# A change to a kernel

A Trainium2 kernel in Tile. Each change is traced through the code before it is run; then its result is given, and at the end why.

## The inputs

From the reference program:

~~~python
D_MODEL = 1024
BATCH = 1
SEQ = 1024
DEPTH = 1
GRID_W = 64
CTX_LEN = 256
EPS = 1e-6
RET_HEADS = 4
RET_QK_DIM = 128
RET_V_DIM = 256
RET_QK_WIDTH = RET_HEADS * RET_QK_DIM
RET_V_WIDTH = RET_HEADS * RET_V_DIM
RET_CHUNK = 128
ROPE_BASE = 10000.0
HY_WIDTH = 512
HY_SHORT = 3
HY_POS_DIM = 33
HY_BANDS = (HY_POS_DIM - 1) // 2
HY_FFN = 64
HY_DECAY_TARGET = 1e-2
HY_FAST_PCT = 0.3
HY_SLOW_PCT = 1.5
N_GROUPS = 4
EXPERTS_PER_GROUP = 8
N_EXPERTS = N_GROUPS * EXPERTS_PER_GROUP
TOP_K = 2
EXPERT_HIDDEN = 512
MOE_BLOCK = 128
IN_WIDTH = 2 * RET_QK_WIDTH + 2 * RET_V_WIDTH + 3 * HY_WIDTH + 2 * D_MODEL
IN_SPLITS = (RET_QK_WIDTH, 2 * RET_QK_WIDTH, 2 * RET_QK_WIDTH + RET_V_WIDTH, 2 * RET_QK_WIDTH + 2 * RET_V_WIDTH, 2 * RET_QK_WIDTH + 2 * RET_V_WIDTH + 3 * HY_WIDTH, 2 * RET_QK_WIDTH + 2 * RET_V_WIDTH + 3 * HY_WIDTH + D_MODEL)
MLA_HEADS = 8
QK_NOPE = 64
QK_ROPE = 32
V_DIM = 64
Q_LORA = 384
KV_LORA = 256
Q_BLOCK = 128
MLA_OUT = MLA_HEADS * V_DIM
def setup_inputs(seed=0):
    out = dict(first_inputs(seed))
    for name, value in second_inputs(seed + 1).items():
        if name != "x":
            out[name + "_2"] = value
    return out
def setup_inputs(seed=0):
    import zlib
    import numpy as np
    out = dict(_drawn_inputs(seed))
    spreads = {}
    factors = {'hy_conv_b': 4.084,
     'hy_ffn_b1': 6.079,
     'hy_ffn_freq': 5.954,
     'hy_ffn_b2': 4.314,
     'router_group_b': 4.868,
     'router_expert_b': 4.748,
     'q_norm_g_2': 8.0,
     'kv_norm_g_2': 4.656,
     'k_k_2': 39.064,
     'k_a_2': 3.049,
     'lnx_g_2': 20.345,
     'lnx_b_2': 44.181,
     'gate_b_2': 6.03,
     'router_group_b_2': 12.191,
     'router_expert_b_2': 16.449,
     'norm_final_g_2': 7.869,
     'norm_ffn_g_2': 5.235}
    for name, (base, spread) in spreads.items():
        noise = np.random.default_rng([zlib.crc32(name.encode()), seed]).standard_normal(out[name].shape)
        drawn = base * np.exp(spread * noise) if base else spread * noise
        out[name] = jnp.asarray(drawn.astype(out[name].dtype))
    for name, factor in factors.items():
        out[name] = (out[name] * factor).astype(out[name].dtype)
    return out
~~~

## The kernel

This version passes the check below. Parts that the changes do not touch are left out, as marked.

~~~python
import math
from contextlib import ExitStack
import numpy as np
import concourse.bass as bass
import concourse.tile as tile
from concourse import mybir
from concourse.masks import make_identity
F32 = mybir.dt.float32
F32R = mybir.dt.float32r
BF = mybir.dt.bfloat16
I32 = mybir.dt.int32
U32 = mybir.dt.uint32
AF = mybir.ActivationFunctionType
OP = mybir.AluOpType
PSUM = bass.MemoryType.PSUM
DRAM = bass.MemoryType.DRAM
P = 128
S = 1024
D = 1024
# ... lines 20 to 23 left out
def dram(t, offset, ap):
    return bass.AP(tensor=t.tensor, offset=t.offset + offset, ap=ap)
class Kern:
    def __init__(self, ctx, tc, I, out, dbg=None):
        self.ctx, self.tc, self.nc, self.I, self.out, self.dbg = ctx, tc, tc.nc, I, out, dbg or {}
        nc = self.nc
        self.const = ctx.enter_context(tc.tile_pool(name="const", bufs=1))
        self.dr = ctx.enter_context(tc.tile_pool(name="dr", bufs=1, space=DRAM))
        self.ident = self.const.tile([P, P], F32, name="ident")
        make_identity(nc, self.ident)
# ... lines 34 to 37 left out
    def split(self, src, hi, lo, lo_eng=None, hi_eng=None):
        nc = self.nc
        if hi_eng is None:
            nc.scalar.activation(hi, src, AF.Copy)
# ... lines 42 to 49 left out
    def load_w(self, pool, parts, kt, raw_bufs=2, bufs=12, half=4, eng=None, tag="", lazy=False, width=512, rpool=None, gain=None):
# ... lines 51 to 62 left out
        def one(i, r):
            with self.tc.high_priority():
# ... lines 65 to 68 left out
                else:
                    nc.scalar.activation(h, r, AF.Copy, scale=gain[:, i:i + 1])
                    nc.vector.scalar_tensor_tensor(l, r, gain[:, i:i + 1], h.bitcast(F32), op0=OP.mult, op1=OP.subtract)
            return h, l
        if lazy:
            return (one(i, r) for i, r in enumerate(raws))
        hl = [one(i, r) for i, r in enumerate(raws)]
        return [x[0] for x in hl], [x[1] for x in hl]
    def columns(self, pool, psum, items, name, eng=None):
# ... lines 78 to 81 left out
        for key, ap in items:
# ... lines 83 to 86 left out
            flat = dram(ap, 0, [[P, rows], [1, P]])
# ... lines 88 to 92 left out
        nc.tensor.transpose(pt[:, :P], st, self.ident)
# ... lines 94 to 96 left out
    def rstd(self, out, ss, n, tmp, eps=EPS):
# ... lines 98 to 101 left out
        nc.vector.reciprocal(out, t)
# ... lines 103 to 106 left out
    def ada_vec(self, pool, psum):
        nc, I = self.nc, self.I
        st = pool.tile([16, P], F32, name="cst", bufs=1)
        nc.sync.dma_start(st[0:8], dram(I["c"], 0, [[P, 8], [1, P]]))
        nc.sync.dma_start(st[8:16], dram(I["c_ctx"], 0, [[P, 8], [1, P]]))
        pt = psum.tile([P, 512], F32, name="pc", tag="pt")
        nc.tensor.transpose(pt[:, :16], st, self.ident[:16, :16])
        self.silu_c = self.const.tile([P, 16], F32, name="silu_c")
        nc.scalar.activation(self.silu_c, pt[:, :16], AF.Silu)
    def ada_part(self, pool, psum, part, name, bufs=4):
# ... lines 117 to 119 left out
        bias = pool.tile([P, 512], F32, name="ada_bias", bufs=1)
        for r in range(4):
            nc.gpsimd.dma_start(bias[32 * r:32 * r + 2], dram(I["ada_b"], part * 2048 + r * 512, [[0, 2], [1, 512]]))
# ... lines 123 to 133 left out
        for r in range(4):
            nc.vector.tensor_tensor(a[32 * r:32 * r + 2], ps[32 * r:32 * r + 2], bias[32 * r:32 * r + 2], OP.add)
        return a
    def rows_T(self, pool, psum, row, ntile, A, B, hi, lo, name):
# ... lines 138 to 142 left out
        for m in range(ntile):
# ... lines 144 to 147 left out
            if m % g == g - 1:
# ... lines 149 to 152 left out
                for k in range(KT):
                    pt = psum.tile([P, 512], F32, name="ptr", tag="pt")
                    for i in range(g):
                        nc.tensor.transpose(pt[:, i * P:(i + 1) * P], xs[m0 + i][:, k * P:(k + 1) * P], self.ident)
                    sl = slice(m0 * P, (m + 1) * P)
                    t = pool.tile([P, 512], F32, name="tT", bufs=2)
                    nc.scalar.activation(t[:, :g * P], pt[:, :g * P], AF.Identity, scale=A[:, k:k + 1], bias=B[:, k:k + 1])
                    self.split(t[:, :g * P], hi[:, k, sl], lo[:, k, sl], hi_eng=nc.vector,
                               lo_eng=nc.gpsimd if k % 2 else None)
    def loaded_rows(self, pool, src, bufs=6, tag="xrow"):
# ... lines 163 to 167 left out
    def mix1_in(self, exz):
# ... lines 169 to 185 left out
        with tc.tile_pool(name="a1", bufs=2) as pool, tc.tile_pool(name="a1t", bufs=2, space=PSUM) as pst, \
# ... lines 187 to 193 left out
            def features(rp, order, one):
                for b0 in range(0, len(order), 4):
                    fs = order[b0:b0 + 4]
                    parts, i = [], 0
                    while i < 4:
                        n = 1
                        while i + n < 4 and fs[i + n] == fs[i] + n:
# ... lines 201 to 204 left out
                    for j, f in enumerate(fs):
                        js = slice(j * P, (j + 1) * P)
                        dst = one(f)
                        for t2 in range(2):
                            ps = psm.tile([P, 512], F32, name="ps")
                            sl = slice(t2 * 512, (t2 + 1) * 512)
# ... lines 211 to 214 left out
            def gate(f):
                bcol = col["g_b"][:, f:f + 1] if f < 8 else col["bT"][:, f - 8:f - 7]
                to = self.gT[f * P:(f + 1) * P] if f < 8 else self.gates[(f - 20) * P:(f - 19) * P]
                def put(ps, sl):
                    t = t512()
                    nc.scalar.activation(t, ps, AF.Silu if f < 8 else AF.Sigmoid, bias=bcol)
                    nc.gpsimd.dma_start(to[:, sl], t)
                return put
            with tc.tile_pool(name="a1r", bufs=2, side="right") as rp, tc.tile_pool(name="fl", bufs=1, side="right") as fp, \
                    tc.tile_pool(name="flm", bufs=2, space=PSUM) as psf:
                with tc.tile_pool(name="a1x", bufs=2) as xp:
# ... lines 226 to 233 left out
                    for j in range(4):
                        nc.tensor.transpose(pt[:, j * P:(j + 1) * P], a0[:, j * P:(j + 1) * P], self.ident)
# ... lines 236 to 247 left out
            with tc.tile_pool(name="a1v", bufs=2) as rp:
# ... lines 249 to 263 left out
                with tc.tile_pool(name="a1h", bufs=2) as hp:
                    x1f, vf = range(12, 16), range(16, 20)
                    x1 = [None]
                    def hy(f):
# ... lines 268 to 271 left out
                        def put(ps, sl):
                            nc.scalar.activation(ut[:, 1 + sl.start:1 + sl.stop], ps, AF.Identity,
                                                 bias=col["bT"][:, c:c + 1])
# ... lines 275 to 287 left out
                            if f in vf:
# ... lines 289 to 291 left out
                                for par in range(2):
                                    pt = pst.tile([P, 512], F32, name="ptz", tag="pt")
                                    for st in range(4):
                                        nc.tensor.transpose(pt[:, st * P:(st + 1) * P],
                                                            acc[:, 256 * st + par:256 * (st + 1):2], self.ident)
# ... lines 297 to 308 left out
    def qkv(self, wp, rp, qp, pst, psm, AB, hh, hl, t512):
# ... lines 310 to 312 left out
        for blk in (2, 3, 0, 1):
# ... lines 314 to 324 left out
            nc.gpsimd.dma_start(bb, dram(b_in, blk * 512, [[0, P], [1, 512]]))
            for m in range(NT + (2 if blk else 0)):
# ... lines 327 to 341 left out
                cosb = rope[:, m, 0, None, :].to_broadcast([P, 4, P])
# ... lines 343 to 347 left out
                for s_ in range(2):
                    for a_ in range(2):
                        nc.gpsimd.tensor_tensor(uv[:, :, a_, s_], tv[:, :, a_, 1 - s_],
                                                sn[:, a_, None, s_].to_broadcast([P, 4, 32]), OP.mult)
# ... lines 352 to 355 left out
                for hd in range(4):
                    nc.tensor.transpose(pt[:, hd * P:(hd + 1) * P], r[:, hd * P:(hd + 1) * P], self.ident)
                rT = t512()
                nc.scalar.activation(rT, pt, AF.Copy)
# ... lines 360 to 379 left out
    def filters(self, outer, psm):
        nc, tc, I = self.nc, self.tc, self.I
        filt = outer.tile([P, 8, 1024], F32, name="filt", bufs=1)
        with tc.tile_pool(name="fg", bufs=2, side="right") as pool:
            one = lambda shape, name: pool.tile(shape, F32, name=name, bufs=1)
            w1, w2, w3 = one([33, 64], "fw1"), one([64, 64], "fw2"), one([64, 1024], "fw3")
            cols = one([64, 8], "fcols")
            feats = one([33, S], "feats")
            nc.gpsimd.dma_start(feats, I["k_feats"])
            nc.gpsimd.dma_start(w1, I["hy_ffn_w1"][0])
            for i, n in enumerate(("hy_ffn_freq", "hy_ffn_b1", "hy_ffn_b2")):
                nc.gpsimd.dma_start(cols[:, i:i + 1], dram(I[n], 0, [[1, 64], [1, 1]]))
            nc.gpsimd.dma_start(w2, I["hy_ffn_w2"][0])
            nc.gpsimd.dma_start(w3, I["hy_ffn_w3"][0])
            tcol, delta = one([P, 8], "tcol"), one([P, 512], "delta")
            nc.gpsimd.dma_start(tcol, I["k_tcol"])
            nc.gpsimd.dma_start(delta, dram(I["k_delta"], 0, [[0, P], [1, 512]]))
            for i in (1, 2):
                nc.vector.tensor_tensor(cols[:, 2 + i:3 + i], cols[:, i:i + 1], cols[:, 0:1], OP.mult)
            hid = [one([64, S], f"hid{i}") for i in range(2)]
            for i in range(2):
                for t2 in range(2):
                    sl = slice(t2 * 512, (t2 + 1) * 512)
# ... lines 403 to 405 left out
            ones = one([P, P], "ones")
            nc.gpsimd.memset(ones, 1.0)
            l1 = [psm.tile([P, 512], F32, name="l1") for d in range(2)]
            for i in range(8):
                dec = pool.tile([P, 512], F32, name="dec")
                nc.scalar.activation(dec, delta, AF.Exp, scale=tcol[:, i:i + 1])
# ... lines 412 to 419 left out
            inv = one([P, 1024], "inv")
            for d in range(2):
                nc.vector.reciprocal(inv[:, d * 512:(d + 1) * 512], l1[d])
# ... lines 423 to 425 left out
    def filters_f(self, filt, psm):
        nc, tc, I = self.nc, self.tc, self.I
        self.Hf = self.scratch("Hf", [4, 512, 512])
        with tc.tile_pool(name="ff", bufs=2, side="right") as pool:
            one = lambda shape, name: pool.tile(shape, F32, name=name, bufs=1)
            for c in range(2):
                E = one([P, 4, 512], "Eev")
                for par in range(2):
# ... lines 434 to 446 left out
                    for f in range(4):
                        if par == 0:
                            nc.scalar.activation(E[:, f], acc[f], AF.Copy, scale=1.0 / 1024)
# ... lines 450 to 455 left out
    def hyena(self, zp, zh, zl, raws, exz, exm):
# ... lines 457 to 460 left out
        with tc.tile_pool(name="hyd", bufs=1) as pool, tc.tile_pool(name="hyp", bufs=1) as pp, tc.tile_pool(name="hym", bufs=8, space=PSUM) as psm:
# ... lines 462 to 473 left out
            with tc.tile_pool(name="hye", bufs=1) as ep:
                T = lambda: ep.tile([P, 512], F32, name="hyt512", bufs=7)
                for fg in ((0, 1), (2,), (3,)):
# ... lines 477 to 486 left out
                    for f in fg:
# ... lines 488 to 493 left out
                        for c in range(2):
                            e = T()
                            nc.scalar.activation(e, EO[f][c], AF.Copy)
# ... lines 497 to 536 left out
            for c in range(4):
                nc.scalar.activation(y1[:, c], ps1[c], AF.Copy)
# ... lines 539 to 555 left out
    def log_sigmoid(self, pool, out, x, n):
        nc = self.nc
        T = lambda nm: pool.tile([P, n], F32, name=nm, bufs=1)
        y, d, s2, p = T("ls_y"), T("ls_d"), T("ls_s2"), T("ls_p")
        nc.scalar.activation(y, x, AF.Abs)
        nc.scalar.activation(y, y, AF.Exp, scale=-1.0)
        nc.vector.tensor_scalar(d, y, 2.0, None, op0=OP.add)
        nc.vector.reciprocal(d, d)
# ... lines 564 to 572 left out
    def decays(self, cp, tp):
        nc, I = self.nc, self.I
        ks = 128.0 ** -0.5
        T = lambda shape, name, dt=F32: tp.tile(shape, dt, name=name)
        dl, lg = T([P, 8], "dl"), T([P, 8], "lg")
        nc.gpsimd.dma_start(dl, dram(I["ret_decay_logit"], 0, [[0, P], [1, 8]]))
# ... lines 579 to 599 left out
        nc.scalar.activation(gc, lg, AF.Exp, scale=128.0)
        Dm = cp.tile([P, 4, P], F32, name="Dm")
        dq = cp.tile([P, 8, P], F32, name="dq")
        for h in range(4):
            nc.vector.tensor_scalar(Dm[:, h], dpos, lg[:, h:h + 1], None, op0=OP.mult)
            nc.vector.scalar_tensor_tensor(Dm[:, h], dneg, lg[:, 4 + h:5 + h], Dm[:, h], op0=OP.mult, op1=OP.add)
            nc.scalar.activation(dq[:, h], rowf, AF.Exp, scale=lg[:, h:h + 1])
            nc.scalar.activation(dq[:, 4 + h], rowb, AF.Exp, scale=lg[:, 4 + h:5 + h])
# ... lines 608 to 610 left out
    def retention(self, pst):
# ... lines 612 to 614 left out
        with tc.tile_pool(name="rtc", bufs=1, side="right") as cp:
            with tc.tile_pool(name="rts", bufs=1, side="right") as tp:
                dk, gc, dq, Dm = self.decays(cp, tp)
            with tc.tile_pool(name="rt", bufs=1, side="right") as pool, \
                    tc.tile_pool(name="rtm", bufs=1, space=PSUM) as psm:
                for h in range(4):
# ... lines 621 to 631 left out
                    def decayed(d, k):
                        kd = pool.tile([P, 4, P], F32, name="kd", bufs=2)[:, :k.shape[1]]
                        nc.scalar.activation(kd, k, AF.Copy, scale=dk[:, 4 * d + h:4 * d + h + 1])
# ... lines 635 to 659 left out
                    for c0 in range(0, NC, 4):
                        qd = pool.tile([P, 2, 4, P], F32, name="qd")
                        for d in range(2):
                            nc.gpsimd.tensor_tensor(qd[:, d], qT[:, c0 * P:(c0 + 4) * P].rearrange("p (c i) -> p c i", c=4),
                                                    dq[:, 4 * d + h, None, :].to_broadcast([P, 4, P]), OP.mult)
# ... lines 665 to 669 left out
                        nc.vector.tensor_tensor(A, pa, Dm[:, h, None, :].to_broadcast([P, 4, P]), OP.mult)
# ... lines 671 to 681 left out
                    for t2 in range(2):
                        cs, sl = slice(4 * t2, 4 * t2 + 4), slice(t2 * 512, (t2 + 1) * 512)
                        nc.gpsimd.tensor_tensor(o[:, cs], o[:, cs], ss[:, 1, cs, None].to_broadcast([P, 4, 256]), OP.mult)
                        for v in range(2):
# ... lines 686 to 689 left out
                            for c in range(4):
                                nc.tensor.transpose(pt[:, c * P:(c + 1) * P], o[:, 4 * t2 + c, v * P:(v + 1) * P], self.ident)
                            nc.vector.tensor_tensor(g, g, pt, OP.mult)
                            nc.gpsimd.dma_start(self.rgT[f * P:(f + 1) * P, sl], g)
    def merge(self, wp, rpool, psm, gates, projs, mixed, tanh=False, order=(0, 1), bufs=12, late=False):
        nc = self.nc
        for b0 in range(0, KT, 4):
            ws = []
            def acts(k0, H, L, src, t2):
                if b0 == 0 and src is not None:
                    sl = slice(t2 * 512, (t2 + 1) * 512)
# ... lines 701 to 721 left out
            for t2 in range(2):
                sl = slice(t2 * 512, (t2 + 1) * 512)
# ... lines 724 to 739 left out
    def mix1(self, exp):
        nc, tc, I = self.nc, self.tc, self.I
        wr = self.wr
        with tc.tile_pool(name="mx", bufs=1, side="right") as mp:
            mixed = mp.tile([P, KT, S], F32, name="mixed")
            with tc.tile_pool(name="mw", bufs=2) as wp, tc.tile_pool(name="mwm", bufs=8, space=PSUM) as psm, \
                    tc.tile_pool(name="mg", bufs=1) as gp, tc.tile_pool(name="mh", bufs=1) as hp:
                hl = [[p.tile([P, kt, S], F32R, name=nm + x) for x in "hl"] for p, nm, kt in ((gp, "rg", 8), (hp, "hy", 4))]
# ... lines 748 to 805 left out
    def scales1(self, pool):
        nc, I = self.nc, self.I
        def row(dst, src):
            nc.gpsimd.dma_start(dst, dram(src, 0, [[0, P], [1, D]]))
            return dst
        one = lambda name: pool.tile([P, D], F32, name=name, bufs=1)
        gt1, sh2 = (row(one(n), self.ada[0, 2 * i:]) for i, n in enumerate(("gt1", "sh2")))
        sc2, self.gt2 = (row(t, self.ada[1, 2 * i:]) for i, t in enumerate((pool.tile([P, D], F32, name="t"), self.const.tile([P, D], F32, name="gt2"))))
        g2 = row(one("g2"), I["norm2_g"])
        nc.vector.scalar_tensor_tensor(g2, sc2, 1.0, g2, op0=OP.add, op1=OP.mult)
        return gt1, g2, sh2
    def scales2(self, pool):
        g2 = pool.tile([P, D], F32, name="g2", bufs=1)
        self.nc.gpsimd.dma_start(g2, dram(self.I["norm_ffn_g_2"], 0, [[0, P], [1, D]]))
        return None, g2, None
    def router_weights(self, pool, sfx):
# ... lines 822 to 824 left out
        for c0, n, nm in ((0, 4, "group"), (4, 32, "expert")):
            nc.gpsimd.dma_start(rw[:, :, c0:c0 + n], I[f"router_{nm}_w{sfx}"][0].rearrange("(k p) n -> p k n", p=P))
            nc.gpsimd.dma_start(rb[:, c0:c0 + n], dram(I[f"router_{nm}_b{sfx}"], 0, [[0, P], [1, n]]))
        return rw, rb
    def logits(self, pool, pst, psm, x, rw):
        nc = self.nc
        xT = pool.tile([P, KT, P], F32, name="uT")
        for h in range(2):
            pt = pst.tile([P, 512], F32, name="pt")
            for k in range(4):
                nc.tensor.transpose(pt[:, k * P:(k + 1) * P], x[:, (4 * h + k) * P:(4 * h + k + 1) * P], self.ident)
            nc.scalar.activation(xT[:, 4 * h:4 * h + 4], pt.rearrange("p (k t) -> p k t", k=4), AF.Copy)
# ... lines 837 to 840 left out
    def router(self, pool, pst, psm, g2, sh2, sfx):
# ... lines 842 to 846 left out
        for k in range(KT):
            nc.tensor.transpose(pc[:, k:k + 1], g2[0:1, k * P:(k + 1) * P], self.ident[0:1, 0:1])
        gc = pool.tile([P, KT], F32, name="gc", bufs=1)
        nc.vector.tensor_copy(gc, pc[:, :KT])
        nc.vector.tensor_tensor(rw, rw, gc[:, :, None].to_broadcast([P, KT, 36]), OP.mult)
# ... lines 852 to 864 left out
    def first_zero(self, pool, hot, d, iota64, n, nm):
        nc = self.nc
        c = pool.tile([P, NT, n], F32, name=nm + "_c", bufs=1)
        i = pool.tile([P, NT], F32, name=nm + "_i", bufs=1)
        at = iota64[:, None, :n].to_broadcast([P, NT, n])
        nc.vector.scalar_tensor_tensor(c, d, 0.0, at, op0=OP.is_equal, op1=OP.mult)
        nc.vector.tensor_reduce(i, c, axis=mybir.AxisListType.X, op=OP.min)
        nc.vector.tensor_tensor(hot, at, i[:, :, None].to_broadcast([P, NT, n]), OP.is_equal)
    def below(self, pool, d, x, n, nm):
        mx = pool.tile([P, NT], F32, name=nm + "_m", bufs=1)
        self.nc.vector.tensor_reduce(mx, x, axis=mybir.AxisListType.X, op=OP.max)
        self.nc.vector.tensor_tensor(d, x, mx[:, :, None].to_broadcast([P, NT, n]), OP.subtract)
    def softmax(self, pool, out, d, n, nm):
        nc = self.nc
        z = pool.tile([P, NT], F32, name=nm + "_z", bufs=1)
        nc.scalar.activation(out, d, AF.Exp)
        nc.vector.tensor_reduce(z, out, axis=mybir.AxisListType.X, op=OP.add)
        nc.vector.reciprocal(z, z)
        nc.vector.tensor_tensor(out, out, z[:, :, None].to_broadcast([P, NT, n]), OP.mult)
# ... lines 884 to 910 left out
    def route(self, pool, psm, sfx, first, twin):
        nc = self.nc
        AX = mybir.AxisListType.X
        T = lambda s, k, dt=F32: pool.tile(s, dt, name="r_" + k, bufs=1)
# ... lines 915 to 923 left out
        nc.vector.tensor_tensor(se, L[:, :, 4:36].rearrange("p m (g e) -> p m g e", g=4),
                                gh[:, :, :, None].to_broadcast([P, NT, 4, 8]), OP.mult)
# ... lines 926 to 929 left out
        for k in range(2):
            self.first_zero(pool, eh[:, k], d[k], iota64, 8, "r_ef")
            nc.vector.tensor_tensor(hot[:, k], gh[:, :, :, None].to_broadcast([P, NT, 4, 8]),
                                    eh[:, k, :, None, :].to_broadcast([P, NT, 4, 8]), OP.mult)
# ... lines 934 to 948 left out
        nc.vector.tensor_tensor(cmp, tot[:, :32, None].to_broadcast([P, 32, 7]),
                                over[:, None].to_broadcast([P, 32, 7]), OP.is_gt)
# ... lines 951 to 980 left out
        wide = lambda x: x[:, None].to_broadcast([P, NT, 32])
# ... lines 982 to 986 left out
        def picked(name, per, scale, op, by):
            big, x, out = T([P, 2, NT, 32], "big"), T([P, 2, NT], name), T([P, 2, NT], name + "i", I32)
            nc.vector.tensor_tensor(big, hv, per[:, None].to_broadcast([P, 2, NT, 32]), OP.mult)
            nc.vector.tensor_reduce(x, big, axis=AX, op=OP.add)
            nc.vector.tensor_scalar(out, x, scale, None, op0=OP.mult)
# ... lines 992 to 997 left out
        for k in range(2):
            ks = slice(k * NT, (k + 1) * NT)
            nc.vector.tensor_tensor(sh[:, ks], iota[:, None].to_broadcast([P, NT, P]),
                                    slot[:, ks, None].to_broadcast([P, NT, P]), OP.is_equal)
            nc.vector.tensor_tensor(h48[:, ks], iota[:, None, :NB].to_broadcast([P, NT, NB]),
                                    blk[:, ks, None].to_broadcast([P, NT, NB]), OP.is_equal)
            nc.vector.tensor_tensor(bt[:, k, :, 0], h48[:, ks], m8[:, :, None].to_broadcast([P, NT, NB]), OP.mult)
# ... lines 1005 to 1012 left out
        nc.scalar.activation(fr[:, 1], ps[:, NB:2 * NB], AF.Copy)
# ... lines 1014 to 1018 left out
        if twin:
            nc.vector.scalar_tensor_tensor(oi[:, 0], place, part, num, op0=OP.is_equal, op1=OP.mult)
            nc.vector.tensor_reduce(col[:, 0:1], oi[:, 0], axis=AX, op=OP.add)
            nc.tensor.transpose(pc[0:1, 0:P], col[:, 0:1], self.ident)
# ... lines 1023 to 1026 left out
        nc.tensor.transpose(pc[0:1, P:2 * P], col[:, 1:2], self.ident)
# ... lines 1028 to 1034 left out
        nc.vector.tensor_tensor(te, eh, ep[:, None].to_broadcast([P, 2, NT, 8]), OP.mult)
        nc.vector.tensor_reduce(top, te, axis=AX, op=OP.add)
        nc.vector.tensor_tensor(den, top[:, 0], top[:, 1], OP.add)
        nc.vector.reciprocal(den, den)
        nc.vector.tensor_tensor(den, den, pst, OP.mult)
        nc.vector.tensor_tensor(wgt, top, den[:, None].to_broadcast([P, 2, NT]), OP.mult)
        w3, bw = T([P, 3, 2, NT], "w3", BF), T([P, 2, NT, 3, NB], "bt", BF)
        for j in range(3):
# ... lines 1043 to 1045 left out
            for k in range(2):
                nc.vector.tensor_tensor(bw[:, k, :, j], h48[:, k * NT:(k + 1) * NT],
                                        w3[:, j, k, :, None].to_broadcast([P, NT, NB]), OP.mult)
# ... lines 1049 to 1053 left out
    def expert_rows(self, pool, pst, ids):
# ... lines 1055 to 1059 left out
        for h in range(2):
            pt = pst.tile([P, 512], F32, name="pt")
            for k in range(4):
                nc.tensor.transpose(pt[:, k * P:(k + 1) * P], xg[:, (4 * h + k) * P:(4 * h + k + 1) * P], self.ident)
# ... lines 1064 to 1066 left out
    def expert(self, pool, wpool, pst, psm, blocks, dst, H, w13, w2, gt, engs=(None,) * 3, end=False):
        nc = self.nc
        hk = H // P
        def hidden(hp):
# ... lines 1071 to 1075 left out
            for k in range(hk):
                nc.tensor.transpose(pt[:, k * P:(k + 1) * P], s[:, k * P:(k + 1) * P], self.ident)
# ... lines 1078 to 1097 left out
        for (sh, sl), (_, ids, wgt) in zip(hid, blocks):
            y = pool.tile([P, D], F32, name="y", bufs=3)
            for b in range(2):
                bs = slice(b * 512, (b + 1) * 512)
                py = psm.tile([P, 512], F32, name="py", bufs=2)
# ... lines 1103 to 1108 left out
                nc.scalar.activation(y[:, bs], py, AF.Copy, scale=wgt)
# ... lines 1110 to 1143 left out
    def moe(self, sfx, H, gt, dst, first, twins, wside, rside):
# ... lines 1145 to 1147 left out
        with tc.tile_pool(name="mw" + sfx, bufs=1, side=wside) as wpool:
# ... lines 1149 to 1151 left out
            with tc.tile_pool(name="me" + sfx, bufs=2) as pool, tc.tile_pool(name="met" + sfx, bufs=2, space=PSUM) as pst, \
# ... lines 1153 to 1160 left out
                one = list(range(first)) + list(range(first + len(twins), 32))
                turns = []
                for t in range(32):
                    j = twins.index(t) if t in twins else None
                    turns.append([one.pop(0)] if j is None else [first + j, 32 + j])
# ... lines 1166 to 1191 left out
    def gain_row(self, pool, name):
        g = pool.tile([P, D], F32, name="gain", bufs=1)
        self.nc.gpsimd.dma_start(g, dram(self.I[name], 0, [[0, P], [1, D]]))
        return g
    def mix2(self, exm, exp):
        nc, tc, I = self.nc, self.tc, self.I
        wr = exm.enter_context(tc.tile_pool(name="wr2", bufs=2, side="right"))
        with tc.tile_pool(name="nx", bufs=1) as mp:
            mixed = mp.tile([P, KT, S], F32, name="mixed")
            with tc.tile_pool(name="nr", bufs=1, side="right") as rp, tc.tile_pool(name="nw", bufs=2, side="right") as wp, \
                    tc.tile_pool(name="ng", bufs=1) as gp, tc.tile_pool(name="nwm", bufs=6, space=PSUM) as psm:
                (rh, rl), (oh, ol) = [[p.tile([P, 4, S], F32R, name=nm + x) for x in "hl"] for nm, p in (("r", rp), ("o", gp))]
                self.merge(wp, wr, psm, self.gates2, [(I["w_br_rwkv_2"][0], 4, rh, rl, self.rwT),
                                                      (I["w_br_mla_2"][0], 4, oh, ol, self.oT)],
# ... lines 1206 to 1229 left out
    def rows2(self, pool, psum, hi, lo):
        nc = self.nc
        g = self.gt2
        nc.sync.dma_start(g, dram(self.I["final_norm_g"], 0, [[0, P], [1, D]]))
        for m in range(NT):
# ... lines 1235 to 1247 left out
            nc.vector.tensor_scalar(dg, self.ident, ss[:, 3:4], None, op0=OP.mult)
# ... lines 1249 to 1255 left out
    def mix2_in(self, ex, exm):
# ... lines 1257 to 1264 left out
        with tc.tile_pool(name="c1", bufs=2) as pool:
            hh = pool.tile([P, KT, S], F32R, name="hh", bufs=1)
            hl = pool.tile([P, KT, S], F32R, name="hl", bufs=1)
            with tc.tile_pool(name="c1t", bufs=2, space=PSUM) as pst, tc.tile_pool(name="c1m", bufs=4, space=PSUM) as psm:
                col = self.col2
                with tc.tile_pool(name="c1w", bufs=2) as wp:
# ... lines 1271 to 1275 left out
                    with tc.tile_pool(name="c1q", bufs=2) as qp:
                        rope = qp.tile([P, NT, 2, 32], F32, name="rope2", bufs=1)
                        nc.gpsimd.dma_start(rope, I["k_rope2"].rearrange("(m p) a d -> p m a d", p=P))
                        def rot(dst, src, m, nh, w):
                            d_, s_ = dst[:, :, w - 32:], src
                            tmp = qp.tile([P, 8, 32], F32, name="rtmp")[:, :nh]
                            nc.vector.tensor_tensor(tmp[:, :, 0:16], s_[:, :, 16:32],
                                                    rope[:, m, None, 1, 0:16].to_broadcast([P, nh, 16]), OP.mult)
                            nc.vector.tensor_tensor(tmp[:, :, 16:32], s_[:, :, 0:16],
                                                    rope[:, m, None, 1, 16:32].to_broadcast([P, nh, 16]), OP.mult)
                            nc.vector.tensor_tensor(d_, s_, rope[:, m, None, 0].to_broadcast([P, nh, 32]), OP.mult)
# ... lines 1287 to 1290 left out
                        for blk in range(2):
# ... lines 1292 to 1298 left out
                            for m in range(NT):
# ... lines 1300 to 1310 left out
                                if m % 4 == 3:
# ... lines 1312 to 1316 left out
                                    for k in range(n):
                                        pt = pst.tile([P, 512], F32, name="ptz", tag="pt")
                                        for i in range(4):
                                            nc.tensor.transpose(pt[:, i * P:(i + 1) * P], zz[m - 3 + i][:, k * P:(k + 1) * P],
                                                                self.ident)
                                        t = t512()
                                        nc.scalar.activation(t, pt, AF.Copy, scale=gain[:, k:k + 1])
                                        self.split(t, H[:, k, ts], L[:, k, ts])
                        wuq = [self.load_w(wp, [I["w_uq_2"][0][:, b * 384:(b + 1) * 384]], 3, bufs=10, half=2) for b in range(2)]
                        for m in range(NT):
                            sl = slice(m * P, (m + 1) * P)
                            q = qp.tile([P, 8, 96], F32, name="qk")
                            for b in range(2):
# ... lines 1330 to 1334 left out
                                nc.scalar.activation(qb[:, :, :64], pv[:, :, :64], AF.Copy)
# ... lines 1336 to 1338 left out
                        for m in range(NT):
# ... lines 1340 to 1342 left out
                            for b in range(2):
# ... lines 1344 to 1347 left out
                                nc.scalar.activation(kk[:, 4 * b:4 * b + 4, :64], pv[:, :, :64], AF.Copy)
                                nc.scalar.activation(vv[:, 4 * b:4 * b + 4], pv[:, :, 64:], AF.Copy)
                            nc.vector.tensor_copy(kk[:, :, 64:], krope[:, m, None].to_broadcast([P, 8, 32]))
# ... lines 1351 to 1366 left out
    def feat_in(self, wp, psm, hh, hl, fs, width=4):
        nc, tc, I, col = self.nc, self.tc, self.I, self.col2
        w_in = I["w_in_2"][0]
        with ExitStack() as ex:
# ... lines 1371 to 1380 left out
            while i0 < len(fs):
                n = 1
                while n < width and i0 + n < len(fs) and fs[i0 + n] == fs[i0] + n:
# ... lines 1384 to 1387 left out
                for j in range(n):
# ... lines 1389 to 1394 left out
                    for t2 in range(2):
                        ps = psm.tile([P, 512], F32, name="ps")
                        sl = slice(t2 * 512, (t2 + 1) * 512)
                        for k in range(KT):
                            self.mm3(ps, wh[k][:, js], wl[k][:, js], hh[:, k, sl], hl[:, k, sl], k == 0, k == KT - 1)
                        if rk:
                            nc.scalar.activation(zt[:, 1 + t2 * 512:1 + (t2 + 1) * 512], ps, AF.Copy)
                        else:
                            t = fp.tile([P, 512], F32, name="t512", bufs=3)
                            nc.scalar.activation(t, ps, AF.Tanh, scale=0.5, bias=gb[:, f - 15:f - 14])
                            nc.gpsimd.dma_start(self.gates2[(f - 15) * P:(f - 14) * P, sl], t)
                    if rk:
                        o = t1k()[:, :S]
                        nc.vector.tensor_scalar(o, zt[:, 1:S + 1], mid[:, f:f + 1], None, op0=OP.mult)
                        nc.vector.scalar_tensor_tensor(o, zt[:, 0:S], col["mu_prev"][:, f:f + 1], o, op0=OP.mult, op1=OP.add)
                        nc.vector.scalar_tensor_tensor(o, zt[:, 2:S + 2], col["mu_next"][:, f:f + 1], o, op0=OP.mult, op1=OP.add)
                        dst = self.rkk[f // 4, f % 4 * P:(f % 4 + 1) * P] if f < 8 else self.zs[f * P:(f + 1) * P]
                        nc.gpsimd.dma_start(dst, o)
                i0 += n
    def mla_values(self, pool):
        nc = self.nc
        self.oT = self.scratch("oT", [512, S])
        self.psum2 = self.scratch("psum2", [8, 2, 2, 512])
        V = pool.tile([P, NT, 8, 129], F32R, name="V", bufs=1)
        one = pool.tile([P, NT, 8], F32, name="vone", bufs=1)
        nc.vector.memset(one, 1.0)
        nc.vector.tensor_copy(V[:, :, :, 64], one)
        for m in range(0, NT, 2):
            v = pool.tile([P, 1024], F32, name="v", bufs=2).rearrange("p (m c) -> p m c", m=2)
            nc.sync.dma_start(v, self.vN2[m * P:(m + 2) * P].rearrange("(m p) c -> p m c", p=P))
            v = v.rearrange("p m (h d) -> p m h d", h=8)
            self.split(v, V[:, m:m + 2, :, 0:64], V[:, m:m + 2, :, 65:129])
        return V
    def mla_head(self, pool, pst, h, out):
        nc = self.nc
        src, hs = {}, slice(h * 96, (h + 1) * 96)
# ... lines 1431 to 1442 stand in the diff
                pt = pst.tile([P, 512], F32, name="pt")
                for i in range(4):
                    nc.tensor.transpose(pt[:96, i * P:(i + 1) * P], src[nm][:, 4 * t2 + i], self.ident)
                sl = slice(t2 * 512, (t2 + 1) * 512)
                self.split(pt[:96], out[nm][0][:96, sl], out[nm][1][:, sl])
                yield
        mx = pool.tile([P, 3, NT], F32, name="mx")
        for m in range(NT):
            for b in range(2):
                ps = pst.tile([P, 512], F32, name="pt")
                nc.tensor.matmul(ps, lhsT=out["q"][0][:96, m * P:(m + 1) * P], rhs=out["k"][0][:96, b * 512:(b + 1) * 512],
                                 start=True, stop=True)
                nc.vector.tensor_reduce(mx[:, b, m:m + 1], ps, axis=mybir.AxisListType.X, op=OP.max)
            yield
        nc.vector.tensor_tensor(mx[:, 2], mx[:, 0], mx[:, 1], OP.max)
        for t2 in range(2):
            pt = pst.tile([P, 512], F32, name="pt")
            for i in range(4):
                nc.tensor.matmul(pt[96:97, i * P:(i + 1) * P], lhsT=mx[:, 2, 4 * t2 + i:4 * t2 + i + 1], rhs=self.ident,
                                 start=True, stop=True, tile_position=(0, 96))
            nc.scalar.activation(out["q"][0][96:97, t2 * 512:(t2 + 1) * 512], pt[96:97], AF.Copy, scale=-1.0)
            yield
# ... lines 1465 to 1471 stand in the diff
            (kh, kl), (qh, ql) = T["k"], T["q"]
            T = {}
            nx = self.mla_head(pool, pst, h + 1, T) if h < 7 else iter(())
            todo = []
            def av(t2, po, k, ph, pl):
                vh, vl = V[:, k, h, 0:65], V[:, k, h, 65:129]
                nc.tensor.matmul(po[:65], lhsT=vh, rhs=ph, start=(k == 0), stop=False)
# ... lines 1479 to 1496 stand in the diff
                for k in range(NT):
                    ks = slice(k * P, (k + 1) * P)
                    ps = pss.tile([P, 512], F32, name="ps")
                    nc.tensor.matmul(ps, lhsT=kh[:, ks], rhs=qh[:, sl], start=True, stop=False)
                    nc.tensor.matmul(ps, lhsT=kh[:96, ks], rhs=ql[:, sl], start=False, stop=False)
                    nc.tensor.matmul(ps, lhsT=kl[:, ks], rhs=qh[:96, sl], start=False, stop=True)
                    p = pool.tile([P, 512], F32, name="p", bufs=3)
                    nc.scalar.activation(p, ps, AF.Exp, scale=scale)
                    ph = pool.tile([P, 512], F32R, name="ph", bufs=3)
# ... lines 1506 to 1511 stand in the diff
            for a in todo:
# ... lines 1513 to 1518 stand in the diff
        self.vs = self.scratch("vs", [16, P, 4, 64])
        self.load_hsel(pool)
        ks = []
        for p in range(4):
            k = pool.tile([P, S], F32, name="kk", bufs=4)
            nc.sync.dma_start(k, self.rkk[1, p * P:(p + 1) * P])
            ks.append(k)
        for t2 in range(2):
            sl = slice(t2 * 512, (t2 + 1) * 512)
            pv = psm.tile([P, 512], F32, name="pk", tag="pt")
            for p in range(4):
                sq = pool.tile([P, 512], F32, name="sq")
                nc.scalar.activation(sq, ks[p][:, sl], AF.Square, scale=col["k_k"][:, p:p + 1])
                self.head_sums(pv, p, sq)
            nr = pool.tile([P, 512], F32, name="nr", bufs=1)
            nc.scalar.activation(nr, pv, AF.Sqrt)
            nc.vector.tensor_scalar(nr, nr, 1e-12, 2.0, op0=OP.max, op1=OP.mult)
            nc.vector.reciprocal(nr, nr)
            for p in range(4):
                ps = psm.tile([P, 512], F32, name="pk", tag="pt")
                self.head_spread(ps, p, nr)
                nc.vector.scalar_tensor_tensor(ks[p][:, sl], ks[p][:, sl], col["k_k"][:, p:p + 1], ps, op0=OP.mult,
                                               op1=OP.mult)
                nc.gpsimd.dma_start(self.rkk[2, p * P:(p + 1) * P, sl], ks[p][:, sl])
        for p in range(4):
            v = pool.tile([P, S + 128], F32, name="v")
            nc.gpsimd.memset(v[:, 0:64], 0.0)
            nc.gpsimd.memset(v[:, S + 64:], 0.0)
            nc.sync.dma_start(v[:, 64:S + 64], self.zs[1024 + p * P:1024 + (p + 1) * P])
            vt = pool.tile([P, 16, 64], F32, name="vt")
            for w0_ in range(0, 17, 4):
                nw = min(4, 17 - w0_)
                pt = psm.tile([P, 4, P], F32, name="pk", tag="pt")
                for i in range(nw):
                    nc.tensor.transpose(pt[:, i], v[:, (w0_ + i) * 64:(w0_ + i) * 64 + P], self.ident)
                ne = min(nw, 16 - w0_)
                if ne > 0:
                    nc.scalar.activation(vt[64:, w0_:w0_ + ne], pt[64:, :ne, 0:64], AF.Copy)
# ... lines 1557 to 1559 left out
    def rwkv_prep(self, pool, psm, psg):
# ... lines 1561 to 1574 left out
        one = lambda shape, name: pool.tile(shape, F32, name=name, bufs=1)
        tri, gm = one([P, 2, P], "tri"), one([P, 2, P], "gm")
        nc.gpsimd.dma_start(tri, I["k_tri"])
        nc.gpsimd.dma_start(gm, I["k_gmask"])
        half = one([P, 12], "half")
        nc.vector.tensor_scalar(half[:, 0:8], col["a0"], 0.5, None, op0=OP.mult)
        nc.vector.tensor_scalar(half[:, 8:12], col["k_a"], 0.5, None, op0=OP.mult)
        aup, ad = one([P, 512], "aup"), one([P, S], "ad")
        nc.sync.dma_start(aup, I["a_up_2"][0].rearrange("d r c -> (d r) c"))
        nc.sync.dma_start(ad, self.zs[1664:1792])
        for d in range(2):
# ... lines 1586 to 1592 left out
            for p, q in [(p, 2 * half + i) for half in (range(2) if d == 0 else (1, 0)) for p in range(4) for i in range(2)]:
# ... lines 1594 to 1603 left out
                T = lambda nm, n=2: pool.tile([P, Q], F32, name=nm, bufs=n)
# ... lines 1605 to 1609 left out
                nc.scalar.activation(a, ps[:, :Q], AF.Tanh, scale=0.5, bias=half[:, 4 * d + p:4 * d + p + 1])
# ... lines 1611 to 1615 left out
                nc.scalar.activation(sig, ps[:, :Q].rearrange("p (i c) -> p i c", i=2), AF.Tanh, scale=0.5)
# ... lines 1617 to 1628 left out
                nc.scalar.activation(en, pc[:, :Q], AF.Exp, scale=-1.0)
# ... lines 1630 to 1650 left out
                for x in range(2):
                    nc.vector.tensor_tensor(G[x], pg[x], gm[:, d, None, :].to_broadcast([P, NC, P]), OP.mult)
# ... lines 1653 to 1657 left out
                nc.sync.dma_start(dram(self.lm[d], m0 * 4096, [[64, P], [8 * 4096, NC], [1, 64]]), G[0][:, :, 0:64])
                bs = pool.tile([P, NC, P], F32, name="bs")
                nc.gpsimd.tensor_tensor(bs, ab[:, :, 128:256], self.dcs[:, d, cq, p:p + 1].to_broadcast([P, NC, P]),
                                        OP.mult)
                pt = psg.tile([P, NC, P], F32, name="pg")
                for c in range(NC):
                    nc.tensor.transpose(pt[:, c], bs[:, c], self.ident)
                bk = pool.tile([P, NC, P], F32, name="bkn")
                nc.scalar.activation(bk, pt, AF.Copy)
# ... lines 1667 to 1688 left out
    def rwkv_inverse2(self, pool, psum, d, tags, groups):
# ... lines 1690 to 1692 left out
        for g in groups:
# ... lines 1694 to 1696 left out
            nc.sync.dma_start(Z, dram(self.zm[d], g * 16 * 8192, [[64, P], [8192, 16], [1, 64]]))
            for h in range(2):
                nc.sync.dma_start(ZT[64 * h + b1:64 * h + b1 + 32],
                                    dram(self.zt[d], (g * 32 + h) * 1024, [[32, 32], [2048, 16], [1, 32]]))
            r1, r2 = [[slice(64 * h + b, 64 * h + b + 32) for h in range(2)] for b in (b1, b2)]
            c2 = slice(b2, b2 + 32)
            for lhs, l, rhs, r, rows, out, where in ((Z, c2, ZT, slice(0, 32), r1, r2, A),
# ... lines 1704 to 1709 left out
                nc.scalar.activation(where[out[0]], ps[out[0]], AF.Copy)
# ... lines 1711 to 1713 left out
    def rwkv_scan(self, pool, psc):
        nc, tc, I = self.nc, self.tc, self.I
        self.yd = [self.scratch(f"yd{i}", [512, S]) for i in range(2)]
        T8 = lambda nm, n=2: pool.tile([P, 2, 4, 64], F32, name=nm, bufs=n)
        PS = lambda nm: psc.tile([P, 2, 4, 64], F32, name=nm, tag="pa", bufs=1)
# ... lines 1719 to 1723 left out
        for i in range(16):
# ... lines 1725 to 1742 left out
            for d, c in enumerate(cs):
                for h in range(2):
                    nc.gpsimd.tensor_tensor(Wd[hs[h], d], W[hs[h], d, :, h],
                                            self.dcs[hs[h], d, c, :, None].to_broadcast([64, 4, 64]), OP.mult)
# ... lines 1747 to 1752 left out
            py = psc.tile([P, 2, 4, 64], F32, name="py", bufs=1)
# ... lines 1754 to 1760 left out
            nc.scalar.activation(W[hs[0], :, :, 0], pu[hs[0]], AF.Copy)
# ... lines 1762 to 1772 left out
            nc.scalar.activation(y, py, AF.Copy)
# ... lines 1774 to 1777 left out
    def mixers2(self, ex):
        tc = self.tc
        ps = lambda c, nm, n, **kw: c.enter_context(tc.tile_pool(name=nm, bufs=n, space=PSUM, **kw))
# ... lines 1781 to 1799 left out
    def rwkv_pre(self, pool, psm):
# ... lines 1801 to 1808 left out
        nc.scalar.activation(gd, gd, AF.Tanh, scale=0.5)
        nc.vector.tensor_scalar(gd, gd, 0.5, 0.5, op0=OP.mult, op1=OP.add)
        pre = {}
        for t2 in range(2):
            for p in range(4):
                sl, pr = slice(t2 * 512, (t2 + 1) * 512), slice(p * P, (p + 1) * P)
# ... lines 1815 to 1826 left out
                nc.scalar.activation(g, ps, AF.Copy)
                pre[t2, p] = bo, g
        return pre
    def rwkv_out(self, pool, psm, pre):
# ... lines 1831 to 1833 left out
        for t2 in range(2):
            sl = slice(t2 * 512, (t2 + 1) * 512)
# ... lines 1836 to 1852 left out
            for p in range(4):
                pr = slice(p * P, (p + 1) * P)
                y, (bo, g) = yc[p], pre[t2, p]
# ... lines 1856 to 1858 left out
                nc.scalar.activation(y, y, AF.Identity, scale=col["lnx_g"][:, p:p + 1], bias=col["lnx_b"][:, p:p + 1])
# ... lines 1860 to 1935 left out
~~~

## The check

Each version is built for the chip and then run in the instruction-level simulator with its race detector on. The run must end, and the outputs must be finite and agree with the reference within bounds. A version can fail by a data race, a semaphore race, a deadlock, NaN or inf, wrong values, a read of memory that it has not written, or a refusal by the build. The simulator fills memory that was never written with NaN and refuses most reads of bytes that still belong to an earlier tile. Tile gives a tile its slot at its first write; tiles of one tag take their slots in the order in which the code first writes them, while other ready work may be reordered; a deadlock over slots is found when the kernel is built. The race detector takes semaphore waits and drains, with what follows from them, as order. Queue order serves between TensorE's matmuls and transposes, except in the row-tile case below; on another engine it does not order a compute instruction's write after an earlier compute instruction's read, whatever the distance. It also counts as data races, when nothing orders them, two engines on one PSUM bank and 32-partition quadrant, reads included; two matmuls from different row tiles of one tiling mode into one bank and quadrant; and two Pool instructions in which different Q7 cores both read or both write the same 16 partitions, the cores being counted from each operand's start partition. A wait on an engine's compute instruction covers its earlier compute instructions. Most reads of SBUF or PSUM bytes last written under another tensor's name are refused, padding included.

## Change 1, to the kernel above

~~~diff
--- before.py
+++ after.py
@@ -1431,12 +1431,12 @@
         for nm, dsrc in (("k", self.KN), ("q", self.qN)):
             src[nm] = pool.tile([P, NT, 96], F32, name="src" + nm)
             nc.sync.dma_start(src[nm], dsrc[:, hs].rearrange("(m p) d -> p m d", p=P))
-            out[nm] = pool.tile([97, S], F32R, name=nm + "h"), pool.tile([96, S], F32R, name=nm + "l")
-        one = pool.tile([P, S], F32, name="one", bufs=1)
-        if h == 0:
-            nc.gpsimd.memset(one[96:97], 1.0)
-            self.one = one
-        nc.scalar.activation(out["k"][0][96:97], self.one[96:97], AF.Copy)
+            if h < 2:
+                self.heads[h][nm] = [pool.tile([96 + x, S], F32R, name=f"{nm}{x}{h}", bufs=1) for x in (1, 0)]
+            out[nm] = self.heads[h % 2][nm]
+        if h < 2:
+            nc.scalar.activation(out["k"][0][96:97].rearrange("p (a b) -> p a b", a=8),
+                                 self.ident[96:97, None, :].to_broadcast([1, 8, P]), AF.Identity, scale=0.0, bias=1.0)
         yield
         for nm in "kq":
             for t2 in range(2):
@@ -1465,7 +1465,7 @@
     def mla(self, pool, V, pss, pst, pso):
         nc = self.nc
         scale = 96.0 ** -0.5
-        T = {}
+        T, self.later, self.heads = {}, [], ({}, {})
         for _ in self.mla_head(pool, pst, 0, T):
             pass
         for h in range(8):
@@ -1479,18 +1479,21 @@
                 nc.tensor.matmul(po[:64], lhsT=vl, rhs=ph, start=False, stop=False)
                 nc.tensor.matmul(po[:65], lhsT=vh, rhs=pl, start=False, stop=(k == NT - 1))
                 if k == NT - 1:
-                    o = pool.tile([65, 512], F32, name="o")
+                    o = pool.tile([65, 512], F32, name="o", bufs=3)
                     nc.scalar.activation(o, po[:65], AF.Copy)
                     z = self.psum2[h, t2]
                     nc.sync.dma_start(z[0:1], o[64:65])
                     r = pool.tile([P, 2, 4], F32, name="zr")
                     nc.sync.dma_start(r[:, 0], z[0].rearrange("(p m) -> p m", p=P))
-                    nc.vector.reciprocal(r[:, 1], r[:, 0])
-                    nc.sync.dma_start(z[1].rearrange("(p m) -> p m", p=P), r[:, 1])
                     zb = pool.tile([64, 512], F32, name="zb")
-                    nc.sync.dma_start(zb, dram(z[1], 0, [[0, 64], [1, 512]]))
-                    nc.gpsimd.tensor_tensor(o[:64], o[:64], zb, OP.mult)
-                    nc.gpsimd.dma_start(self.oT[h * 64:(h + 1) * 64, t2 * 512:(t2 + 1) * 512], o[:64])
+                    def inverse():
+                        nc.vector.reciprocal(r[:, 1], r[:, 0])
+                        nc.sync.dma_start(z[1].rearrange("(p m) -> p m", p=P), r[:, 1])
+                        nc.sync.dma_start(zb, dram(z[1], 0, [[0, 64], [1, 512]]))
+                    def scaled(h=h):
+                        nc.gpsimd.tensor_tensor(o[:64], o[:64], zb, OP.mult)
+                        nc.gpsimd.dma_start(self.oT[h * 64:(h + 1) * 64, t2 * 512:(t2 + 1) * 512], o[:64])
+                    self.later += [[4, inverse], [8, scaled]]
             for t2 in range(2):
                 po = pso.tile([P, 512], F32, name="po")
                 sl = slice(t2 * 512, (t2 + 1) * 512)
@@ -1506,6 +1509,10 @@
                     pl = pool.tile([P, 512], F32R, name="pl", bufs=3)
                     self.split(p, ph, pl)
                     next(nx, None)
+                    for x in self.later:
+                        x[0] -= 1
+                    while self.later and self.later[0][0] <= 0:
+                        self.later.pop(0)[1]()
                     todo.append((t2, po, k, ph, pl))
                     if len(todo) > 1:
                         av(*todo.pop(0))
@@ -1513,6 +1520,9 @@
                 av(*a)
             for _ in nx:
                 pass
+            if h == 7:
+                for x in self.later:
+                    x[1]()
             yield
     def rwkv_keys(self, pool, psm):
         nc, col = self.nc, self.col2
~~~

### Trace

1. The diff, hunk by hunk.
 - mla_head setup: `out[nm]` stops being two fresh tiles per head. It becomes a lookup in `self.heads[h % 2]`, whose eight F32R tiles (k10, k00, q10, q00, k11, k01, q11, q01; 97 or 96 rows by 1024) are made for h = 0 and 1 with `bufs=1`. The tile "one", its memset and the per-head Copy into row 96 of k go. An Identity activation on `self.ident[96:97]` with scale 0.0 and bias 1.0 replaces them, for h < 2 only.
 - mla start: `self.later` and `self.heads` are created.
 - av's closing branch: "o" gets `bufs=3`. The reciprocal with its two DMAs, and the multiply with the store to `oT`, become closures queued with counters 4 and 8.
 - k loop: counters are decremented, and ready closures run before `todo.append`.
 - Head 7: the remaining closures run before the last `yield`.

2. New row-96 write, first as operands. `out["k"][0][96:97].rearrange("p (a b) -> p a b", a=8)` is 1 x 8 x 128, and the input is ident row 96 broadcast to [1, 8, 128]. Both start at partition 96 and hold 1024 elements, with the partition in dim 0 and a zero step only in a later dim of a source. Is the value right? The Trainium skill's ScalarE page gives func(scale * in + bias): 0.0 times a finite 0 or 1, plus 1.0, is 1.0. ident was filled by `make_identity` in the constructor and no printed line overwrites it, so no NaN enters. A numeric bias appears on no other printed Identity call, but that page says bias can be an immediate or a [128,1] pointer operand. The source is SBUF, legal for ScalarE. This closes, with a small remainder over how the builder accepts the constant 1.0.

3. Does row 96 of k survive to heads 2 to 7? The remaining writers of `out["k"][0]` are `self.split(pt[:96], out[nm][0][:96, sl], ...)`, which touches rows 0 to 95. The row-96 activation in the t2 loop writes `out["q"][0]` only. So k10 row 96 serves heads 0, 2, 4, 6 and k11 row 96 serves 1, 3, 5, 7. Each is written before the first score matmul, because head 0's generator is drained before the loop and head 1's is drained by `for _ in nx`. Bytes and tensor name agree, since the tile is never reallocated.

4. Buffer overwrite between heads. During head h, `nx` writes parity (h+1)%2.
 - h=0: nx fills heads[1] for the first time while the scores read heads[0].
 - h=1: nx fills heads[0] for head 2. All of head 0's `kh`, `kl`, `qh`, `ql` reads stand earlier in the code. The leftover `todo` calls use only ph, pl and V.
 - h=6: nx fills heads[1] for head 7 after head 5's reads. At h=7 nx is empty.
 Could a rewrite overtake an earlier read? The tile is the same object, so TensorE reads, and the split's own read of hi, are in its access history. Rewrites by ScalarE or the lo engine get waits for them. No same-engine write after read takes the place of those: the score readers are on TensorE and the writers are not. The ident and ones-row accesses are not rewritten in the printed lines.

5. Closures and late binding. Does `inverse` or `scaled` see a later o, r, z, zb or t2? Those are locals or parameters of the individual `av` call, so every call has its own cells. `h` is the loop variable of mla, and it does change before the closure runs; `def scaled(h=h)` freezes it during head h. The destination rows and columns therefore match the head and half that produced `o`.

6. Counter run. `av(0, k=7)` of head h happens at t2=1, k=0, after the decrement loop, and queues [4, inverse0], [8, scaled0].
 - k=1..4: inverse0 reaches 0 at k=4 and runs.
 - k=7: scaled0 stands at 1. After the loop the leftover `av(1, k=7)` queues [4, inverse1], [8, scaled1].
 - Head h+1, t2=0: k=0 runs scaled0 of head h; k=3 runs inverse1; k=7 runs scaled1.
 - t2=1, k=0: the next head's av0 queues into an empty list.
 The front-only pop never holds back a ready entry, because counters are in list order.
 - Head 7: scaled(6,0) at t2=0, k=0; inverse(6,1) at k=3; scaled(6,1) at k=7; inverse(7,0) at t2=1, k=4. The flush then runs scaled(7,0), inverse(7,1), scaled(7,1), in dependency order. All 16 blocks of `oT` are stored before the last `yield`.

7. Slots. Can the delays deadlock?
 - "zr": first write in av, last read in inverse. inverse0 (k=4) precedes av1 and inverse1 precedes the next av0, so one slot would do.
 - "zb": first write inside inverse, read in scaled; the order is write0, read0, write1, read1, even in the flush. One slot would do.
 - "o": o0 is live from av0 until scaled0, and o1 is written before scaled0. Two are live at most, and three slots exist.
 `po` is still released by the Copy into o, unmoved, so PSUM turnover is unchanged.

8. Ordering of the moved DMAs. `z[1]` is written from `r[:, 1]` and read into zb inside one closure, and `z[0]` goes out and back in av as before. Both go through the scratch `psum2`, allocated by `self.scratch`, whose lines are left out; each (h, t2) region is used once. The Trainium skill's DMA page says two DMAs on one queue are not ordered and need the completion semaphore. Tile supplies it from the tracked accesses, in the same order as issued before. The Pool multiply reads o and zb at partitions 0 to 63 and writes o there, so each core stays on its own partitions.

9. Space. The pool's default `bufs` is on a left-out line. The earlier code wrote head h+1's tiles while head h's were still read, so it needed two slots for each of the four tags: 8 x 4 KiB = 32 KiB. Now there are eight single slots, again 32 KiB. "one" gives back 4 KiB and a third "o" slot adds 2 KiB. Growth is not positive.

10. Weighing. The riskiest new access is the in-place rewrite of heads[h % 2] two heads later, with row 96 of k relied on throughout. It is closed by `[:96, sl]` in the split and by the tracked readers of one tile. The deferred normalisation is closed by `h=h`, the per-call locals, `bufs=3` and the head-7 flush. What is left is the builder's handling of `bias=1.0` with scale 0.0. The forecast is a pass.

Verdict before the run: it passes the check (chance of passing: 86 in 100).

### Result

The version passed the check.

## Why change 1 passed

A near version produced NaN or inf:

~~~text
NonfiniteError: oT_22663 has 32768 nan elements, 12.5%
~~~

From that version to this one:

~~~diff
--- before.py
+++ after.py
@@ -1491,5 +1491,5 @@
                         nc.sync.dma_start(z[1].rearrange("(p m) -> p m", p=P), r[:, 1])
                         nc.sync.dma_start(zb, dram(z[1], 0, [[0, 64], [1, 512]]))
-                    def scaled():
+                    def scaled(h=h):
                         nc.gpsimd.tensor_tensor(o[:64], o[:64], zb, OP.mult)
                         nc.gpsimd.dma_start(self.oT[h * 64:(h + 1) * 64, t2 * 512:(t2 + 1) * 512], o[:64])
~~~

The change could most easily have broken at the deferred store. `scaled` no longer runs inside `av`. `self.later += [[4, inverse], [8, scaled]]` queues it, and the k loop decrements after each `next(nx, None)`. For half 0 of a head, `av` with k=7 runs at t2=1, k=0, after that trip's decrement. Seven decrements follow in the head, and the eighth comes at k=0 of the next head. Half 1 is queued after the loop and runs at k=7 of the next head's first half. Both stores of heads 0 to 6 thus run while mla's `h` is already h+1. `def scaled(h=h)` freezes the head; `o`, `zb` and `t2` are locals or a parameter of each `av` call, so they need no freezing.

The near version differs only in `def scaled():`. There head 0 stores to rows 64 to 127, and rows 0 to 63 of `oT` are never written. The message's 32768 elements are 64 x 512, one head's half; 12.5% makes the counted region 262144 = 512 x 512, likely one half of `oT`, with 1 head of 8 missing. The rule is Python's late binding, from the code; the message's counts fit it, and the check's NaN fill explains the value. For head 7, the flush before the last `yield` stores what is left.

On a chip. No chip run of this version is shown, and a pass in the simulator leaves that open.

The trace in hindsight. Steps 5 and 6 decided it: step 5 names `def scaled(h=h)` as what freezes the rows, and step 6 shows that the stores run in the next head. Recounted, its trips (k=4, then k=0, k=3 and k=7 of the next head, and head 7's flush) agree with the code. The result settles, for the build and the simulator, the doubt over `bias=1.0` with scale 0.0, the reuse of `self.heads[h % 2]` and the slot orders of step 7. Step 9 rests on the pool's default `bufs`, and steps 4 and 8 partly on `scratch` and on the rest of `split`, all left out.

To carry over. When work inside a loop is moved into closures that run in a later iteration, list each name the closure reads and check whether it is a per-call local or a loop variable that has advanced by then; also check that the last iteration flushes the queue.
